# A change to a kernel

A Trainium2 kernel in Tile. Each change is traced through the code before it is run; then its result is given, and at the end why.

## The inputs

From the reference program:

~~~python
D_MODEL = 1024
BATCH = 1
SEQ = 512
DEPTH = 2
SSM_GROUP_CH = 16
SSM_GROUPS = D_MODEL // 32
SSM_WIDTH = SSM_GROUPS * SSM_GROUP_CH
SSM_STATE = 64
DT_MIN = 1e-3
DT_MAX = 1e-1
EIG_CLIP = 1e-4
HEAD_DIM = 64
ATTN_HEADS = D_MODEL // 128
ATTN_WIDTH = ATTN_HEADS * HEAD_DIM
Q_BLOCK = 128
N_IN = SSM_WIDTH + 3 * ATTN_WIDTH + ATTN_HEADS + 2 * D_MODEL
D_FF = ((8 * D_MODEL + 3 * 256 - 1) // (3 * 256)) * 256
N_MOD = 6
RMS_EPS = 1e-6
kernel_name = "hybrid_s5_fox_gated_block"
_drawn_inputs = setup_inputs
def setup_inputs(seed: int = 0) -> dict:
    key = jax.random.key(seed)
    ks = jax.random.split(key, 32)
    f32 = jnp.float32
    nrm = lambda k, shape, s: jax.random.normal(k, shape, f32) * s
    L, D, G, P, H = DEPTH, D_MODEL, SSM_GROUPS, SSM_STATE, SSM_GROUP_CH
    lam_im0 = jnp.pi * jnp.arange(P, dtype=f32)
    return {
        "x": nrm(ks[0], (BATCH, SEQ, D), 1.0),
        "c": nrm(ks[1], (BATCH, D), 1.0),
        "w_ada": nrm(ks[2], (L, D, N_MOD * D), 0.5 * D ** -0.5),
        "b_ada": nrm(ks[3], (L, N_MOD * D), 0.02),
        "g_pre_mix": 1.0 + nrm(ks[4], (L, D), 0.02),
        "g_post_mix": 1.0 + nrm(ks[5], (L, D), 0.02),
        "g_pre_ffn": 1.0 + nrm(ks[6], (L, D), 0.02),
        "g_post_ffn": 1.0 + nrm(ks[7], (L, D), 0.02),
        "w_in": nrm(ks[8], (L, D, N_IN), D ** -0.5),
        "lam_re": -0.5 + nrm(ks[9], (L, G, P), 0.01),
        "lam_im": lam_im0 + nrm(ks[10], (L, G, P), 0.01),
        "log_dt": jax.random.uniform(ks[11], (L, G), f32, math.log(DT_MIN), math.log(DT_MAX)),
        "b_re": nrm(ks[12], (L, G, P, H), (2 * H) ** -0.5),
        "b_im": nrm(ks[13], (L, G, P, H), (2 * H) ** -0.5),
        "c_re": nrm(ks[14], (L, G, H, P), (2 * P) ** -0.5),
        "c_im": nrm(ks[15], (L, G, H, P), (2 * P) ** -0.5),
        "d_skip": nrm(ks[16], (L, SSM_WIDTH), 1.0),
        "w_glu": nrm(ks[17], (L, SSM_WIDTH, SSM_WIDTH), SSM_WIDTH ** -0.5),
        "b_glu": nrm(ks[18], (L, SSM_WIDTH), 0.02),
        "b_f": jax.random.uniform(ks[19], (L, ATTN_HEADS), f32, 1.0, 5.0),
        "w_pa": nrm(ks[20], (L, SSM_WIDTH, D), SSM_WIDTH ** -0.5),
        "w_pb": nrm(ks[21], (L, ATTN_WIDTH, D), ATTN_WIDTH ** -0.5),
        "w_o": nrm(ks[22], (L, D, D), D ** -0.5),
        "w_ffn_gate": nrm(ks[23], (L, D, D_FF), D ** -0.5),
        "w_ffn_up": nrm(ks[24], (L, D, D_FF), D ** -0.5),
        "w_ffn_down": nrm(ks[25], (L, D_FF, D), D_FF ** -0.5),
    }
def setup_inputs(seed=0):
    import zlib
    import numpy as np
    out = dict(_drawn_inputs(seed))
    spreads = {}
    factors = {'g_pre_mix': 5.599,
     'g_post_mix': 6.293,
     'g_pre_ffn': 5.119,
     'g_post_ffn': 6.879,
     'lam_re': 64.0,
     'lam_im': 11.197,
     'log_dt': 15.536,
     'b_re': 20.527,
     'b_im': 20.955,
     'c_re': 20.299,
     'c_im': 18.779,
     'b_glu': 8.0}
    for name, (base, spread) in spreads.items():
        noise = np.random.default_rng([zlib.crc32(name.encode()), seed]).standard_normal(out[name].shape)
        drawn = base * np.exp(spread * noise) if base else spread * noise
        out[name] = __import__('jax').numpy.asarray(drawn.astype(out[name].dtype))
    for name, factor in factors.items():
        out[name] = (out[name] * factor).astype(out[name].dtype)
    return out
~~~

## The kernel

This version passes the check below. Parts that the changes do not touch are left out, as marked.

~~~python
import contextlib
import numpy as np
import concourse.bacc as bacc
import concourse.bass as bass
import concourse.tile as tile
from concourse import mybir
from concourse.bass_utils import run_bass_kernel_spmd
from concourse.masks import make_identity
F32 = mybir.dt.float32
F32R = mybir.dt.float32r
BF16 = mybir.dt.bfloat16
I32 = mybir.dt.int32
AF = mybir.ActivationFunctionType
ALU = mybir.AluOpType
PSUM = bass.MemoryType.PSUM
L, S, D, FF = 2, 512, 1024, 2816
KT = D // 128
FT = FF // 128
H = 8
NP = 16
ROUND = 12582912.0
VB_ADA, VG1, VG2, VG3, VG4, VBG, VBF, VD = 0, 48, 56, 64, 72, 80, 84, 85
NV = 89
class Weave:
    def __init__(self, tc):
        self.tc = tc
        self.t = 0.0
        self.side = []
    def add(self, gen, delay=0.0, lift=0):
        self.side.append([self.t + delay, gen, lift])
    def step(self, e):
        try:
            with self.tc.high_priority(offset=e[2]) if e[2] else contextlib.nullcontext():
                e[0] = self.t + next(e[1])
        except StopIteration:
            self.side.remove(e)
    def poll(self):
        for e in list(self.side):
            if e[0] <= self.t:
                self.step(e)
    def wait(self, cond):
        while not cond():
            e = min(self.side, key=lambda e: e[0])
            self.t = max(self.t, e[0])
            self.step(e)
    def run(self, jobs, look=11.0, ring=3):
        i, ahead, held, got = 0, 0.0, 0, []
        for k, (cost, (_, n), prep, body) in enumerate(jobs):
# ... lines 49 to 58 left out
def trunk(tc, a, out, dbg=None):
    nc = tc.nc
    v, g, sc, te = nc.vector, nc.gpsimd, nc.scalar, nc.tensor
    W = Weave(tc)
    def mm(o, lhsT, rhs, **kw):
        te.matmul(o, lhsT, rhs, **kw)
        n = rhs.free_size()
        if any(kw.get("tile_position", (0, 0))):
            W.t += 0.025
        else:
            W.t += n / 2400 * (1 if rhs.dtype != F32 else 2 if kw.get("is_transpose") else 4)
    with contextlib.ExitStack() as ctx:
        ctx.enter_context(tc.manual_schedule(engines={mybir.EngineType.PE}))
        cp = ctx.enter_context(tc.tile_pool(name="cp", bufs=1))
        wp = ctx.enter_context(tc.tile_pool(name="wp", bufs=2))
        bp = ctx.enter_context(tc.tile_pool(name="bp", bufs=1))
        qp = ctx.enter_context(tc.tile_pool(name="qp", bufs=11))
        tp = ctx.enter_context(tc.tile_pool(name="tp", bufs=4))
        sp = ctx.enter_context(tc.tile_pool(name="sp", bufs=4))
        pg = ctx.enter_context(tc.tile_pool(name="pg", bufs=4, space=PSUM))
        ps = ctx.enter_context(tc.tile_pool(name="ps", bufs=2, space=PSUM))
        def slot(i, dt=F32, name="b", shape=(128, 4, 512)):
            return bp.tile(list(shape), dt, tag=f"slot{i}", name=name)
        def quad(shape=(128, 2, 512), dt=F32, name="p"):
            return qp.tile(list(shape), dt, tag="quad", name=name)
        def tmp(shape=(128, 512), dt=F32, name="t"):
            return tp.tile(list(shape), dt, tag="tmp", name=name)
        def ch(name="c"):
            return tp.tile([128, 2, 256], F32, tag="ch", name=name, bufs=4)
        def half(name="f"):
            return tp.tile([128, 256], F32, tag="half", name=name, bufs=3)
        def gps(name="gp"):
            return pg.tile([128, 512], F32, tag="g", name=name)
        def mps(name="mp"):
            return ps.tile([128, 512], F32, tag="m", name=name)
        def aps(name="ap"):
            return ps.tile([128, 512], F32, tag="s", name=name)
        xT = cp.tile([128, KT, S], F32, name="xT")
        vec = cp.tile([128, L, NV], F32, name="vec")
        lam = cp.tile([128, 3, L * NP], F32, name="lam")
        cc = cp.tile([128, KT], F32, name="cc")
# ... lines 100 to 104 left out
        ident = cp.tile([128, 128], F32, name="ident")
        make_identity(nc, ident)
        ones = cp.tile([128, 32], F32, name="ones")
        g.memset(ones, 1.0)
        eye4 = cp.tile([128, 128], F32, name="eye4")
# ... lines 110 to 112 left out
        cond = cp.tile([128, KT], F32, name="cond")
        sc.activation(cond, cc, AF.Silu)
        mod = cp.tile([128, L, 48], F32, name="mod")
        modg = cp.tile([128, L, 4, 8], F32, name="modg")
        hbg = cp.tile([128, L, 4], F32, name="hbg")
        v.tensor_scalar(hbg, vec[:, :, VBG:VBG + 4], 0.5, None, ALU.mult)
        have = set()
        def derive(l, m, c0, c1):
            sl = mod[:, l, 8 * m + c0:8 * m + c1]
            def gv(at):
                return vec[:, l, at + c0:at + c1]
            if m == 1:
# ... lines 125 to 151 left out
        def ada_later(ns, pace):
            for n in ns:
                l, m = divmod(n, 6)
                for hf in range(2):
                    acc = sp.tile([128, 512], F32, tag="acc", name="acc", bufs=1)
                    for q in range(4):
                        w = wp.tile([128, 1024], F32, tag="wraw", name="aw", bufs=3)
                        nc.sync.dma_start(w, a["w_ada"][n - 2, hf, q])
                        for i in range(2):
                            kt = 2 * q + i
                            wk = w[:, 512 * i:512 * i + 512]
                            if kt == 0:
                                v.tensor_scalar(acc, wk, cond[:, 0:1], None, ALU.mult)
                            else:
                                v.scalar_tensor_tensor(acc, wk, cond[:, kt:kt + 1], acc, ALU.mult, ALU.add)
                        yield pace if q < 3 else pace + 2.0
                    p = aps("adap")
                    av = acc.rearrange("p (m j i) -> p m j i", m=4, j=4)
                    for j in range(4):
                        mm(p[32 * j:32 * j + 32, 0:128], ones, av[:, :, j, :], start=True, stop=True,
                           tile_position=(0, 32 * j))
                    tr = tmp([128, 128], name="adat")
                    v.transpose(tr, p[:, 0:128])
                    c0, c1 = 4 * hf, 4 * hf + 4
                    v.tensor_tensor(mod[:, l, 8 * m + c0:8 * m + c1],
                                    tr.rearrange("p (m r) -> p m r", r=32)[:, :, 0],
                                    vec[:, l, 8 * m + c0:8 * m + c1], ALU.add)
                    derive(l, m, c0, c1)
        def unit(src, n=1024, at=None, lo_eng=None, pin=False):
            raw = wp.tile([128, 1024], F32, tag="wraw", name="wraw", bufs=3)
            nc.sync.dma_start(raw[:, 0:n], src)
            if at is None:
                w = wp.tile([128, 2, 1024], F32R, tag="wpair", name="wpair", bufs=3)
# ... lines 185 to 192 left out
        def at_quads():
            return quad([128, 1024], F32R, "khi"), quad([128, 1024], F32R, "klo")
        def at_slot(i):
            t = slot(i, F32R, "kept", (128, 2, 1024))
            return t[:, 0], t[:, 1]
        ALL = slice(0, 512)
        HALF = (slice(0, 256), slice(256, 512))
        def gemm(p, w, xs, kts, off=0, first=True, last=True, cs=ALL):
            hi, lo = w
            n = len(kts)
            for i, kt in enumerate(kts):
                c = off + 128 * i
                xh, xl = (x[:, cs] for x in xs(kt))
                mm(p[:, cs], hi[:, c:c + 128], xh, start=(first and i == 0), stop=False)
                mm(p[:, cs], hi[:, c:c + 128], xl, start=False, stop=False)
                mm(p[:, cs], lo[:, c:c + 128], xh, start=False, stop=(last and i == n - 1))
                if cs is ALL or i % 2:
                    W.poll()
        def split_x(hi, lo, src):
            sc.copy(hi, src)
            v.tensor_tensor(lo, src, hi.bitcast(F32), ALU.subtract)
        def kpair(ts):
            return lambda kt: (ts[0][kt // 4][:, kt % 4], ts[1][kt // 4][:, kt % 4])
        H_PRIO = [300, 200, 100, 0]
        X_ENG = "vvgg"
        def rms_sums(sqs, n):
# ... lines 219 to 225 left out
            m, y, t1, t2 = (sp.tile([128, nt], F32, tag=x, name=x, bufs=2) for x in ("nm", "ny", "nt", "nu"))
            yi = sp.tile([128, nt], I32, tag="nyi", name="nyi", bufs=2)
# ... lines 228 to 240 left out
        def rms_rows(yf, n):
            y, f = yf
            q = mps("rbp")
            for t in range(n // 128):
                mm(q[:, 128 * t:128 * t + 128], y[:, t:t + 1].to_broadcast([128, 128]), ident,
                   is_transpose=True, start=True, stop=True)
            return q, f
        def rms_bcast(rows, n):
            rb = half("rb") if n == 256 else tmp(name="rb")
            sc.mul(rb, rows[0][:, 0:n], rows[1])
            return rb
        def add_sq(acc, src, k, e=None):
            n = src.shape[-1]
            if k == 0:
                sc.activation(acc, src, AF.Square)
            else:
                t = half("sqt") if n == 256 else tmp(name="sqt")
                sc.activation(t, src, AF.Square)
                (e or g).tensor_tensor(acc, acc, t, ALU.add)
        def new_h(r):
            t = [slot(i, F32R, "h") for i in r]
            return [t[0], t[2]], [t[1], t[3]]
# ... lines 263 to 288 left out
            def __init__(self, r):
                self.r, self.hs, self.made = r, None, [0, 0]
            def ready(self, hf, j=4):
                W.wait(lambda: self.made[hf] >= j)
# ... lines 293 to 338 left out
        def y_tile(l, which, ys, acc, p, m, k, cs):
            gi = 1 if which == 0 else 3
            if which:
                o = ys[m // 4][:, m % 4, cs]
                v.tensor_tensor(o, p[:, cs], o, ALU.add)
                add_sq(acc[:, cs], o, k, v if cs is not ALL else None)
                sc.activation(o, o, AF.Copy, scale=modg[:, l, gi, m:m + 1])
                return
            sc.activation(ys[m // 4][:, m % 4, cs], p[:, cs], AF.Copy, scale=modg[:, l, gi, m:m + 1])
            add_sq(acc[:, cs], p[:, cs], k, v if k > 5 else None)
        def small(name):
            return cp.tile([128, L * NP], F32, name=name)
        bank = []
        def sm():
            t, n = bank
            bank[1] = n + 1
            return t[n % 64 // 32][:, n % 32]
        def TT(x, y, op):
            o = sm()
            v.tensor_tensor(o, x, y, op)
            return o
        def TS(x, s1, op0, s2=None, op1=None):
            o = sm()
            if op1 is None:
                v.tensor_scalar(o, x, s1, None, op0)
            else:
                v.tensor_scalar(o, x, s1, s2, op0, op1)
            return o
        def STT(x, s, y, op0, op1):
            o = sm()
            v.scalar_tensor_tensor(o, x, s, y, op0, op1)
            return o
        def rnd(x, scale):
            k = TS(x, scale, ALU.mult)
            k = TS(k, ROUND, ALU.add)
            return TS(k, ROUND, ALU.subtract)
# ... lines 375 to 388 left out
        def cmul(xr, xi, yr, yi):
            re = TT(TT(xr, yr, ALU.mult), TT(xi, yi, ALU.mult), ALU.subtract)
            im = TT(TT(xr, yi, ALU.mult), TT(xi, yr, ALU.mult), ALU.add)
            return re, im
        def unitize(xr, xi):
            n = TT(TT(xr, xr, ALU.mult), TT(xi, xi, ALU.mult), ALU.add)
            f = TS(n, -0.5, ALU.mult, 1.5, ALU.add)
            return TT(xr, f, ALU.mult), TT(xi, f, ALU.mult)
        rho4 = small("rho4")
        f0 = [small("f0r"), small("f0i")]
        lpw = [cp.tile([128, L * NP, 3], F32, name=f"lpw{i}") for i in range(2)]
        lpn = [cp.tile([128, L * NP, 3], F32, name=f"lpn{i}") for i in range(2)]
        lpd = [cp.tile([128, L * NP, 4], F32, name=f"lpd{i}") for i in range(2)]
        head = cp.tile([128, 2, L * NP, 8], F32, name="head")
        phs = [[small(f"ph{k}{i}") for i in range(2)] for k in range(4)]
        def ssm_small():
            bank[:] = [[quad([128, 32, L * NP], name="bank") for _ in range(2)], 0]
            held = quad([128, 32, L * NP], name="held")
            lre = held[:, 0]
            v.tensor_scalar(lre, lam[:, 0], -1e-4, None, ALU.min)
# ... lines 409 to 428 left out
            v.tensor_copy(e, expf(ar))
            yield
            p = TS(z, 1.0 / 362880, ALU.mult)
            for c in (-1.0 / 5040, 1.0 / 120, -1.0 / 6):
# ... lines 433 to 441 left out
            v.tensor_copy(c1[1], ci)
            yield
            lp = [[lpd[i][:, :, 3 - k] for i in range(2)] for k in range(4)]
            for i in range(2):
# ... lines 446 to 450 left out
            for k in range(3):
                for i in range(2):
                    v.tensor_copy(lpw[i][:, :, k], lp[k][i])
                    v.tensor_scalar(lpn[i][:, :, k], lp[k][i], -1.0, None, ALU.mult)
            yield
            n = TT(TT(lre, lre, ALU.mult), TT(lam[:, 1], lam[:, 1], ALU.mult), ALU.add)
            inv = sm()
# ... lines 458 to 464 left out
            e2 = TT(e, e, ALU.mult)
            v.tensor_tensor(rho4, e2, e2, ALU.mult)
            cr, ci = unitize(*cmul(c1[0], c1[1], c1[0], c1[1]))
            v.memset(head[:, 0, :, 0], 1.0)
            v.memset(head[:, 1, :, 0], 0.0)
            for k in range(7):
                cr, ci = unitize(*cmul(cr, ci, cr, ci))
                if k < 3:
                    rotate(v, head, [cr, ci], 1 << k, L * NP)
                else:
                    v.tensor_copy(phs[k - 3][0], cr)
                    v.tensor_copy(phs[k - 3][1], ci)
        def rotate(e, tab, ph, n, npr):
            sh = [128, 2, npr, n]
            pb = [x.unsqueeze(1).unsqueeze(3).to_broadcast(sh) for x in ph]
            xy = quad([128, 2, 2, npr, n], name="rt")
            x, y = xy[:, 0], xy[:, 1]
            src = tab[:, :, :, 0:n]
            e.tensor_tensor(x, src, pb[0], ALU.mult)
            e.tensor_tensor(y, src, pb[1], ALU.mult)
            e.tensor_tensor(tab[:, 0, :, n:2 * n], x[:, 0], y[:, 1], ALU.subtract)
            e.tensor_tensor(tab[:, 1, :, n:2 * n], x[:, 1], y[:, 0], ALU.add)
        def ssm_quarter(l, q, st):
            ps4 = slice(NP * l + 4 * q, NP * l + 4 * q + 4)
            C = quad([128, 1024], name="C")
            bc = C[:, 0:256].rearrange("p (k a b) -> p k a b", k=4, a=4)
            b0 = C[:, 256:512].rearrange("p (k a g b) -> p k a g b", k=2, a=4, g=2)
            cxy = C[:, 512:768].rearrange("p (i k a b) -> p i k a b", i=2, k=2, a=4)
            cf = C[:, 768:896].rearrange("p (k a b) -> p k a b", k=2, a=4)
            nc.sync.dma_start(bc, a["bc"][:, l, q])
            def halves(tile, k0, k1):
                for h in range(2):
                    yield slice(64 * h, 64 * h + 64), tile[64 * h:64 * h + 64, :, k0:k1, h, :]
            def pmul(e, w, pw, pn, n, re, im, k0):
                sh = [128, 4, n, 16]
                wb = [w[:, i].unsqueeze(2).to_broadcast(sh) for i in range(2)]
                pb = [x[:, ps4].unsqueeze(3).to_broadcast(sh) for x in pw]
                qb = [x[:, ps4].unsqueeze(3).to_broadcast(sh) for x in pn]
                xy = quad([128, 4, 4, n, 16], name="pm")
                e.tensor_tensor(xy[:, 0], wb[0], pb[0], ALU.mult)
                e.tensor_tensor(xy[:, 1], wb[1], pb[1], ALU.mult)
                e.tensor_tensor(xy[:, 2], wb[0], qb[1], ALU.mult)
                e.tensor_tensor(xy[:, 3], wb[1], qb[0], ALU.mult)
                for pr, o in halves(re, k0, k0 + n):
                    e.tensor_tensor(o, xy[pr, 0], xy[pr, 1], ALU.subtract)
                for pr, o in halves(im, k0, k0 + n):
                    e.tensor_tensor(o, xy[pr, 2], xy[pr, 3], ALU.add)
            B = quad([128, 2, 4, 4, 2, 16], name="B")
            g.memset(B, 0.0)
            pmul(g, bc[:, 0:2], lpd, lpd, 4, B[:, 0], B[:, 1], 0)
            v.memset(b0, 0.0)
            for h in range(2):
                pr = slice(64 * h, 64 * h + 64)
                v.tensor_copy(b0[pr, :, :, h, :], bc[pr, 0:2])
            f = [f0[i][:, ps4].unsqueeze(1).unsqueeze(3).to_broadcast([128, 2, 4, 16]) for i in range(2)]
            v.tensor_tensor(cxy[:, 0], bc[:, 2:4], f[0], ALU.mult)
            v.tensor_tensor(cxy[:, 1], bc[:, 2:4], f[1], ALU.mult)
            v.tensor_tensor(cf[:, 0], cxy[:, 0, 0], cxy[:, 1, 1], ALU.subtract)
            v.tensor_tensor(cf[:, 1], cxy[:, 0, 1], cxy[:, 1, 0], ALU.add)
            G = quad([128, 2, 4, 4, 2, 16], name="G")
            g.memset(G, 0.0)
            pmul(v, cf, lpw, lpn, 3, G[:, 0], G[:, 1], 1)
            for h in range(2):
                pr = slice(64 * h, 64 * h + 64)
                v.tensor_copy(G[pr, 0, :, 0, h, :], cf[pr, 0])
                v.tensor_scalar(G[pr, 1, :, 0, h, :], cf[pr, 1], -1.0, None, ALU.mult)
            T = quad([128, 2, 4, 128], name="T")
            g.tensor_copy(T[:, :, :, 0:8], head[:, :, ps4])
            for k in range(4):
                rotate(g, T, [phs[k][i][:, ps4] for i in range(2)], 8 << k, 4)
            yield WAIT["b"][l]
            blt = quad([128, 2, 4, 128], name="blt")
            for i in range(2):
                p = mps("bltp")
                for j in range(4):
                    mm(p[:, 128 * j:128 * j + 128], B[:, i, j].rearrange("p a b c -> p (a b c)"),
                       ident, is_transpose=True, start=True, stop=True)
                sc.copy(blt[:, i].rearrange("p a b -> p (a b)"), p)
            yield WAIT["g"][l]
            M = quad([128, 2, 4, 128], name="M")
            g.memset(M[:, 0], 0.0)
            p = mps("mtp")
            for im in range(2):
                for j in range(4):
                    mm(p[32 * j:32 * j + 32, 0:128], b0[:, im, j].rearrange("p b c -> p (b c)"),
                       G[:, im, j].rearrange("p a b c -> p (a b c)"), start=(im == 0), stop=(im == 1),
                       tile_position=(0, 32 * j))
            row = C[:, 896:1024]
            v.scalar_tensor_tensor(row, eye4, vec[:, l, VD + q:VD + q + 1], p[:, 0:128], ALU.mult, ALU.add)
            for r in range(4):
                for j in range(4):
                    sc.copy(M[32 * r:32 * r + 32, 0, j, 32 * r:128], row[32 * j:32 * j + 32, 0:128 - 32 * r])
            while "U" not in st:
                yield 0.5
            U = st["U"]
            S_ = []
            for i in range(2):
                p = aps("sp")
                for j in range(4):
                    mm(p[:, 128 * j:128 * j + 128], blt[:, i, j], U[:, 4 * q + j], start=True, stop=True)
                S_.append(p)
            tq = [T[:, i].rearrange("p a b -> p (a b)") for i in range(2)]
            w, x = quad(name="w"), quad(name="rx")
            v.tensor_tensor(w[:, 0], S_[0], tq[0], ALU.mult)
            v.tensor_tensor(x[:, 1], S_[0], tq[1], ALU.mult)
            v.tensor_tensor(x[:, 0], S_[1], tq[1], ALU.mult)
            v.tensor_tensor(w[:, 1], S_[1], tq[0], ALU.mult)
            v.tensor_tensor(w[:, 0], w[:, 0], x[:, 0], ALU.add)
            v.tensor_tensor(w[:, 1], w[:, 1], x[:, 1], ALU.subtract)
            for i in range(2):
                for j in range(4):
                    pr = NP * l + 4 * q + j
                    o = w[:, i, 128 * j:128 * j + 128]
                    v.tensor_tensor_scan(o, rho4[:, pr:pr + 1].to_broadcast([128, 128]), o, 0.0,
                                         ALU.mult, ALU.add)
            X, x = quad([128, 2, 4, 128], name="X"), quad([128, 2, 4, 128], name="rx")
            g.memset(X[:, :, :, 0:1], 0.0)
            sv = [w[:, i].rearrange("p (a b) -> p a b", a=4)[:, :, 0:127] for i in range(2)]
            tv = [T[:, i, :, 0:127] for i in range(2)]
            Xs, xs = [X[:, i, :, 1:128] for i in range(2)], [x[:, i, :, 0:127] for i in range(2)]
            v.tensor_tensor(Xs[0], sv[0], tv[0], ALU.mult)
            v.tensor_tensor(xs[0], sv[1], tv[1], ALU.mult)
            v.tensor_tensor(Xs[0], Xs[0], xs[0], ALU.subtract)
            v.tensor_tensor(Xs[1], sv[0], tv[1], ALU.mult)
            v.tensor_tensor(xs[1], sv[1], tv[0], ALU.mult)
            v.tensor_tensor(Xs[1], Xs[1], xs[1], ALU.add)
            if q < 3:
                W.add(ssm_quarter(l, q + 1, st))
            yield WAIT["x"][l]
            p = mps("yp")
            for j in range(4):
                o = p[:, 128 * j:128 * j + 128]
                mm(o, U[:, 4 * q + j], M[:, 0, j], start=True, stop=False)
                for i in range(2):
                    mm(o, X[:, i, j], G[:, i, j].rearrange("p a b c -> p (a b c)"), start=False, stop=(i == 1))
            zn = M[:, 1].rearrange("p j (a b) -> p j a b", a=4)
            sc.activation(zn.rearrange("p j a b -> p a j b"),
                          p.rearrange("p (a j b) -> p a j b", a=4, j=4), AF.Gelu_apprx_tanh)
            yield WAIT["z"][l]
            p = mps("ztp")
            for j in range(4):
                mm(p[:, 128 * j:128 * j + 128], M[:, 1, j], ident, is_transpose=True, start=True, stop=True)
            z = st["z"]
            sc.copy(z[:, q].rearrange("p (c j) -> p j c", j=4), p.rearrange("p (j c) -> p j c", j=4))
            st["nz"] = q + 1
            if (l, q) == (0, 3):
                W.add(ada_later([2, 3, 4], 4.0))
        def u_chunks(st, un, u_slot):
            U = slot(u_slot, name="U", shape=(128, NP, 128))
            for q in range(4):
                p = mps("utp")
                for j in range(4):
                    mm(p[:, 128 * j:128 * j + 128], un[:, 4 * q + j].rearrange("p a b -> p (a b)"),
                       ident, is_transpose=True, start=True, stop=True)
                sc.copy(U[:, 4 * q:4 * q + 4].rearrange("p a b -> p (a b)"), p)
                if q < 3:
                    yield 1.2
            yield 1.5
            st["U"] = U
        jobs = []
        def job(cost, n, prep, body):
            jobs.append((cost, (n, n) if isinstance(n, int) else n, prep, body))
        def tok_part(p, w, hx, q, lhs_cols, ks=(0, 1)):
            for kk in ks:
                kt = 2 * q + kk
                wh, wl = (x[:, 512 * kk:512 * kk + 512] for x in w)
                for t in range(4):
                    xh, xl = (lhs_cols(x, t) for x in hx(kt))
                    mm(p[t], xh, wh, start=(kt == 0), stop=False)
                    mm(p[t], xh, wl, start=False, stop=False)
                    mm(p[t], xl, wh, start=False, stop=(kt == KT - 1))
                    if t % 2:
                        W.poll()
        def tok_jobs(src, st, lhs_cols, evac):
            box = []
            def body(q, w):
                if q == 0:
                    box.extend(gps("tokp") for _ in range(4))
                tok_part(box, w, st["hx"], q, lhs_cols)
                if q == 3:
                    evac(box)
            for q in range(4):
                job(5.2, 1, lambda q=q: unit(src[q]), lambda w, q=q: body(q, w))
        def chunk_cols(x, j):
            return x.rearrange("p (c j) -> p j c", j=4)[:, j]
        def u_done(st, R, p):
            un = slot(R[7], name="un", shape=(128, NP, 4, 32))
            for j in range(4):
                sc.copy(un[:, :, j], p[j].rearrange("p (a b) -> p a b", b=32))
            W.add(u_chunks(st, un, R[8]), 1.0)
        def qk_evac(st, m, p, cs):
            if m < 4:
                sc.activation(st["q"][:, m, cs], p[:, cs], AF.Copy, scale=-0.125)
            else:
                sc.copy(st["k"][:, m - 4, cs], p[:, cs])
        def qk_src(l, m):
            return a["w_q"][l, m] if m < 4 else a["w_k"][l, m - 4]
        def start_ssm(l, R, st):
            st["z"] = slot(R[9], name="z")
            st["nz"] = 0
            W.add(ssm_quarter(l, 0, st), SSMD if l == 0 else 0.0)
        def forget(l, st, fw):
            p = gps("fp")
            for kt in range(KT):
                xh, xl = st["hx"](kt)
                mm(p, fw[:, kt], xh, start=(kt == 0), stop=False)
                mm(p, fw[:, kt], xl, start=False, stop=(kt == KT - 1))
            fa, fb, fc = (tmp([8, 512], name=n) for n in ("fa", "fb", "fc"))
            sc.activation(fb, p[32:40, :], AF.Identity, bias=vec[32:40, l, VBF:VBF + 1])
            v.tensor_tensor(fa, p[0:8, :], fb, ALU.add)
# ... lines 675 to 678 left out
            v.tensor_tensor(fa, fa, fb, ALU.subtract)
            v.tensor_tensor_scan(fc, ones[0:8, 0:1].to_broadcast([8, 512]), fa, 0.0, ALU.mult, ALU.add)
            st["cum"] = tc.dram_tile([8, 512], F32, name=f"cumd{l}")
            nc.sync.dma_start(st["cum"], fc)
        def f_weights(l):
            fraw = sp.tile([128, KT, 8], F32, tag="fraw", name="fraw", bufs=1)
            nc.sync.dma_start(fraw, a["w_f"][l])
            fw = wp.tile([128, KT, 128], F32R, tag="wraw", name="fw", bufs=3)
            g.memset(fw.bitcast(F32), 0.0)
            sc.copy(fw[:, :, 0:8], fraw)
            v.tensor_tensor(fw[:, :, 32:40], fraw, fw[:, :, 0:8].bitcast(F32), ALU.subtract)
            return fw
        def attention(l, st):
# ... lines 692 to 694 left out
            def decay(hp):
                cb = cbs[hp] = [tmp(name="cb") for _ in range(2)]
                for e in range(2):
                    nc.sync.dma_start(cb[e], st["cum"][2 * hp + e:2 * hp + e + 1, :].to_broadcast([128, 512]))
# ... lines 699 to 712 left out
            def scores(hp, i):
# ... lines 714 to 728 left out
                for e in range(2):
                    s = ss[e]
                    mn, rs, rr = (sp.tile([128, 1], F32, tag=t, name=t) for t in ("mn", "rs", "rr"))
# ... lines 732 to 737 left out
            def turn(i, sx):
                n = 128 * (i + 1)
                pt = quad(name="pt")
                for e in range(2):
                    tps = mps("tps")
                    for j in range(i + 1):
                        mm(tps[:, 128 * j:128 * j + 128], sx[:, e, 128 * j:128 * j + 128], ident,
                           is_transpose=True, start=True, stop=True)
                    sc.copy(pt[:, e, 0:n], tps[:, 0:n])
                return pt
            def output(hp, i, pt):
                if i == 3:
                    ah.append(quad(dt=F32R, name="ah"))
                o = gps("ops")
                for j in range(i + 1):
                    for e in range(2):
                        h = 2 * hp + e
                        mm(o[64 * e:64 * e + 64, 0:128], vs[:, j, 64 * h:64 * h + 64],
                           pt[:, e, 128 * j:128 * j + 128], start=(j == 0), stop=(j == i),
                           tile_position=(0, 64 * e))
                cs = slice(128 * i, 128 * i + 128)
                split_x(ah[hp][:, 0, cs], ah[hp][:, 1, cs], o[:, 0:128])
# ... lines 760 to 794 left out
        def mix_jobs(l, R, st, done, nxt):
            def f_job(at):
                if at == FP[l]:
                    job(3.5, 0, lambda: f_weights(l), lambda fw: forget(l, st, fw))
            for m in range(done, 8):
                def body(w, m=m):
                    p = gps("qkp")
                    gemm(p, w, st["hx"], range(KT))
                    qk_evac(st, m, p, ALL)
                job(5.2, 1, lambda m=m: unit(qk_src(l, m)), body)
                f_job(m)
            def v_evac(p):
                st["v"] = slot(R[6], name="v")
                for t in range(4):
                    sc.copy(st["v"][:, t], p[t])
# ... lines 810 to 812 left out
            def ga_body(w, m):
                if m == 0:
                    t = slot(R[7], name="ma")
                    ma.extend(t[:, i] for i in range(4))
                if m >= 4:
                    ma.append(tp.tile([128, 512], F32, tag="ch", name="ma", bufs=4))
                p = gps("gap")
                gemm(p, w, st["hx"], range(KT))
                sc.activation(ma[m], p, AF.Tanh, scale=0.5)
# ... lines 822 to 849 left out
            def pa_body(w, m0):
                for i in range(2):
                    p = gps("pap")
                    gemm(p, w, lambda kt: (yh[kt], yl[kt]), range(4), off=512 * i)
                    o = ma[m0 + i]
                    v.scalar_tensor_tensor(o, o, 1.0, p, ALU.add, ALU.mult)
                if m0 == 6:
                    st["pa"] = True
            sgs = []
            def gb_body(w, m):
                if m % 4 == 0:
                    t = slot(R[8 + m // 4], name="sg")
                    sgs.extend(t[:, i] for i in range(4))
                p = gps("gbp")
                gemm(p, w, st["hx"], range(KT))
                sc.activation(sgs[m], p, AF.Tanh, scale=0.5)
# ... lines 866 to 889 left out
            def wo_end(p, hf, m, k, end):
                y_tile(l, 0, o_st["y"], o_st["acc"], p, m, k, HALF[hf])
                if end:
                    W.add(finish(l, 0, o_st["y"], o_st["acc"], hf, nxt), WAIT["y"][0])
            def wo_four(ws):
                W.wait(lambda: (l, 2) in have)
                o_st["y"] = [slot(R[4 + i], name="y") for i in range(2)]
                o_st["acc"] = tmp(name="sq")
                p = [gps("wop") for _ in range(4)]
                for k0, k1 in ((0, 6), (6, 8)):
                    for m in range(4):
                        o_st[m] = ws[m]
                        gemm(p[m], [x[:, 128 * k0:] for x in ws[m]], kpair(ms), range(k0, k1),
                             first=(k0 == 0), last=(k1 == KT), cs=HALF[0])
                for m in range(4):
                    wo_end(p[m], 0, m, m, False)
            def wo_body(w, hf, m, k, end):
                if hf == 0:
                    o_st[m] = w
                p = gps("wop")
                gemm(p, o_st[m], kpair(ms), range(KT), cs=HALF[hf])
                wo_end(p, hf, m, k, end)
            def wo_unit(m):
                return unit(a["w_o"][l, m], at=at_slot(R[{0: 6, 2: 8, 5: 7, 6: 9}[m]]) if m in (0, 2, 5, 6) else at_quads(),
                            lo_eng=eng[LO_O[m]])
            job(10.4, 0, lambda: [wo_unit(m) for m in range(4)], wo_four)
            for m in range(4, 8):
                job(2.6, 0, lambda m=m: wo_unit(m), lambda w, m=m: wo_body(w, 0, m, m, m == 7))
            for k, m in enumerate((1, 0, 5, 3, 2, 6, 4, 7)):
                job(2.6, 0, None, lambda _, k=k, m=m: wo_body(None, 1, m, k, k == 7))
        def ffn_jobs(l, R, prev, nxt):
            act = {}
            def hx(kt):
                return kpair(prev.hs)(kt)
            def new_act(f):
                if f == 4 or f >= 16:
                    act[f] = quad(dt=F32R, name="act")
                    return
                n = f if f < 4 else f - 1 if f < 8 else f - 8
                if n % 2 == 0:
                    t = slot(R[n // 2], F32R, "act", (128, 2, 2, 512))
                    act[f], act[f + 1] = t[:, 0], t[:, 1]
            def silu(pa, cs):
                t = tmp([128, cs.stop - cs.start], name="sil")
                sc.activation(t, pa[:, cs], AF.Silu)
                return t
            def joined(f, t, pb, cs):
                t2 = tmp([128, cs.stop - cs.start], name="actf")
                v.tensor_tensor(t2, t, pb[:, cs], ALU.mult)
                split_x(act[f][:, 0, cs], act[f][:, 1, cs], t2)
            kept = {}
            def pair_first(ws, hf):
                cs = HALF[hf]
                if hf == 0:
                    kept[0], kept[1] = ws[0:2], ws[2:4]
                    for f in range(4):
                        new_act(f)
                p = [[gps("gtp"), gps("upp")] for f in range(2)]
                for j in range(4):
                    prev.ready(hf, j + 1)
                    for f in range(2):
                        for i in range(2):
                            kts = range(2 * j, 2 * j + 2)
                            gemm(p[f][i], [x[:, 256 * j:] for x in kept[f][i]], hx, kts, first=(j == 0),
                                 last=(j == 3), cs=cs)
                    W.poll()
                for f in range(2):
                    joined(f, silu(p[f][0], cs), p[f][1], cs)
            def one(f, ws, cs):
                pa = gps("gtp")
                gemm(pa, ws[0], hx, range(KT), cs=cs)
                t = silu(pa, cs)
                pb = gps("upp")
                gemm(pb, ws[1], hx, range(KT), cs=cs)
                joined(f, t, pb, cs)
            def kept_one(f, ws, hf):
                if hf == 0:
                    kept[f] = ws
                    if f == 4:
                        new_act(f)
                one(f, kept[f], HALF[hf])
            def gu(f, at):
                return [unit(a[w][l, f], at=at[i]() if at[i] else None, lo_eng=eng[LO_F[f][i]])
                        for i, w in enumerate(("w_gate", "w_up"))]
            def in_r(i):
                return lambda: at_slot(R[i])
            job(10.4, (1, 0), lambda: gu(0, [at_quads, at_quads]) + gu(1, [at_quads, None]), lambda ws: pair_first(ws, 0))
            job(5.2, (2, 0), lambda: gu(4, [None, None]), lambda ws: kept_one(4, ws, 0))
            job(5.2, 0, lambda: gu(2, [at_quads, at_quads]), lambda ws: kept_one(2, ws, 0))
            job(5.2, 0, lambda: gu(3, [in_r(2), in_r(3)]), lambda ws: kept_one(3, ws, 0))
            job(10.4, (0, 1), None, lambda _: pair_first(None, 1))
            job(5.2, (0, 2), None, lambda _: kept_one(4, None, 1))
            job(5.2, 0, None, lambda _: kept_one(2, None, 1))
            job(5.2, 0, None, lambda _: kept_one(3, None, 1))
            box = {}
            def gate(w, f):
                p = gps("gtp")
                gemm(p, w, hx, range(KT))
                box[f] = silu(p, ALL)
                if f == 6 and l == 0:
                    W.add(ada_later(range(5, 12), 3.6))
            def up(w, f):
                new_act(f)
                p = gps("upp")
                gemm(p, w, hx, range(KT))
                joined(f, box.pop(f), p, ALL)
            d_st = {}
            def ax(kt):
                return act[kt][:, 0], act[kt][:, 1]
            def d_unit(m, k0, k1, at=None):
                return unit(a["w_down"][l, m, :, 128 * k0:128 * k1], 128 * (k1 - k0), at=at)
            def down_first(w, m):
                if m == 0:
                    d_st["y"] = [slot(R[4 + j], name="y") for j in range(2)]
                p = gps("dnp")
                gemm(p, w, ax, range(8))
                sc.copy(d_st["y"][m // 4][:, m % 4], p)
            for f in range(5, FT):
                job(5.2, 1, lambda f=f: unit(a["w_gate"][l, f]), lambda w, f=f: gate(w, f))
# ... lines 1009 to 1013 left out
            def down(w, m, i, k, cs):
                if (m, i) == (0, 0):
                    W.wait(lambda: (l, 5) in have)
                    d_st["acc"] = tmp(name="sq")
                if i == 0:
                    box["p"] = gps("dnp")
                k0, k1 = cuts[i]
                gemm(box["p"], w, ax, range(k0, k1), first=(i == 0), last=(i == 1), cs=cs)
                if i == 1:
                    y_tile(l, 1, d_st["y"], d_st["acc"], box["p"], m, k, cs)
# ... lines 1024 to 1027 left out
            def half_down(w, hf, m, i, end):
                if hf == 0:
                    dk[m, i] = w
                down(dk[m, i], m, i, m, HALF[hf])
                if end:
                    W.add(finish(l, 1, d_st["y"], d_st["acc"], hf, nxt), WAIT["y"][1])
            def kept_at(m, i):
                return at_slot(R[2 * m - 2 + i]) if m < 6 else at_quads() if m == 6 else None
            for hf in range(2):
                for m in range(4, KT):
                    for i in range(2):
                        job(2.3, (hf == 0, hf) if m == 7 else 0,
                            None if hf else lambda m=m, i=i: d_unit(m, *cuts[i], at=kept_at(m, i)),
                            lambda w, hf=hf, m=m, i=i: half_down(w, hf, m, i, (m, i) == (7, 1)))
        def first_jobs(l, R, prev, st):
            kept = {}
            def first4(ws, hf):
                cs = HALF[hf]
                if hf == 0:
                    st["q"] = slot(R[4], name="q")
                    for m in range(4):
                        kept[m] = ws[m]
                p = [gps("qkp") for _ in range(4)]
                for j in range(4):
                    prev.ready(hf, j + 1)
                    for m in range(4):
                        gemm(p[m], [x[:, 256 * j:] for x in kept[m]], st["hx"], range(2 * j, 2 * j + 2),
                             first=(j == 0), last=(j == 3), cs=cs)
                for m in range(4):
                    qk_evac(st, m, p[m], cs)
            def body(w, hf, m):
                if (hf, m) == (0, 4):
                    st["k"] = slot(R[5], name="k")
                if hf == 0:
                    kept[m] = w
                p = gps("qkp")
                gemm(p, kept[m], st["hx"], range(KT), cs=HALF[hf])
                qk_evac(st, m, p, HALF[hf])
            def w_unit(m):
                return unit(qk_src(l, m), at=at_slot(R[m]) if m > 5 else None if m == 2 else at_quads(), lo_eng=eng[LO_Q[m]])
            for hf in range(2):
                job(10.4, ((1, 0), (0, 1))[hf], None if hf else lambda: [w_unit(m) for m in range(4)],
# ... lines 1070 to 1073 left out
            tok_jobs(a["w_u"][l], st, chunk_cols, lambda p: u_done(st, R, p))
        WARM = [40, 20, 0, 0, 0]
        SSMQ = [1, 1, 0, 2]
        smalls = ssm_small()
        ACQ = 0
        FP = [3, 34]
        ORD = [0, 0, 0]
        eng = {"g": g, "v": v}
        LO_F = ["gv", "gv", "gg", "gg", "vv"]
        LO_O = "vgvgvvvg"
        LO_Q = "gggggggg"
        NXT = 0
        SSMD = 25.0
        w_next = None
        WAIT = {"h": (8.0, 8.0), "y": (2.0, 2.0), "f": (8.0, 8.0), "b": (13.0, 14.0), "g": (2.0, 2.0), "x": (13.0, 13.0),
                "z": (5.0, 6.0), "s": (4.2, 4.2), "t": (5.0, 5.6), "o": (2.6, 2.6), "m": (3.0, 3.0), "n": (2.5, 2.5)}
        R = list(range(10))
        st = {}
        def warm(n):
            if n:
                p = mps("warm")
                for _ in range(n):
                    mm(p[:, 0:128], ident, ident, start=True, stop=True)
        warm(WARM[0])
        acc = [tmp(name="sq") for _ in range(2)]
        for k in range(KT):
            e = k % 2
            t = acc[e] if k < 2 else tmp(name="sqt")
            if e and k < 7:
                v.tensor_tensor(t, xT[:, k], xT[:, k], ALU.mult)
            else:
# ... lines 1105 to 1114 left out
        for q in range(4):
# ... lines 1116 to 1119 left out
            if q < ACQ:
                w = w_next or unit(a["w_u"][0, q], lo_eng=g)
                with tc.issue_after(ic):
                    w_next = unit(a["w_u"][0, q + 1], lo_eng=g)
            else:
                w = w_next or unit(a["w_u"][0, q], lo_eng=g)
                w_next = None
            warm(WARM[q + 1])
            if q < 3 and ORD[q] == 0:
                ada_first(q + 1)
            tok_part(pu, w, st["hx"], q, chunk_cols, (0,))
            if q < 3 and ORD[q] == 1:
                ada_first(q + 1)
            tok_part(pu, w, st["hx"], q, chunk_cols, (1,))
# ... lines 1134 to 1137 left out
        for l in range(L):
# ... lines 1139 to 1146 left out
            R = R[6:10] + R[0:6]
        W.run(jobs)
        W.wait(lambda: not W.side)
def pack(inp):
    f = {k: np.asarray(x) for k, x in inp.items()}
    o = {}
    def tiles(w):
        l, k, m = w.shape
        w = w.reshape(l, k // 128, 128, m // 128, 128).transpose(0, 3, 2, 1, 4)
        return np.ascontiguousarray(w.reshape(l, m // 128, 128, k))
    def pairs(w):
        t = tiles(w)
        l, m, p, k = t.shape
        t = t.reshape(l, m // 2, 2, p, k).transpose(0, 1, 3, 2, 4)
        return np.ascontiguousarray(t.reshape(l, m // 2, p, 2 * k))
    def wide(w):
        w = w.reshape(L, 4, 2, 128, 512).transpose(0, 1, 3, 2, 4)
        return np.ascontiguousarray(w.reshape(L, 4, 128, 1024))
# ... lines 1165 to 1186 left out
    vec = np.zeros((128, L, NV), np.float32)
    def cols(at, w):
        n = w.shape[1] // 128
        vec[:, :, at:at + n] = w.reshape(L, n, 128).transpose(2, 0, 1)
# ... lines 1191 to 1199 left out
    def gs(w):
        w = w.reshape((L, NP, 2, 64) + w.shape[3:])
        w = np.moveaxis(w, (2, 3), (0, 1))
        return w.reshape((128,) + w.shape[2:])
# ... lines 1204 to 1210 left out
def kernel(**inputs):
# ... lines 1212 to 1214 left out
    for name, arr in packed.items():
        arrays[f"in_{name}_dram"] = arr
        args[name] = nc.dram_tensor(f"in_{name}_dram", arr.shape, mybir.dt.from_np(arr.dtype),
                                    kind="ExternalInput").ap()
    out = nc.dram_tensor("out_0_dram", (128, KT, S), F32, kind="ExternalOutput").ap()
# ... lines 1220 to 1225 left out
~~~

## The check

Each version is built for the chip and then run in the instruction-level simulator with its race detector on. The run must end, and the outputs must be finite and agree with the reference within bounds. A version can fail by a data race, a semaphore race, a deadlock, NaN or inf, wrong values, a read of memory that it has not written, or a refusal by the build. The simulator fills memory that was never written with NaN and refuses most reads of bytes that still belong to an earlier tile. Tile gives a tile its slot at its first write; tiles of one tag take their slots in the order in which the code first writes them, while other ready work may be reordered; a deadlock over slots is found when the kernel is built.

## Change 1, to the kernel above

~~~diff
--- before.py
+++ after.py
@@ -484,7 +484,7 @@
             e.tensor_tensor(y, src, pb[1], ALU.mult)
             e.tensor_tensor(tab[:, 0, :, n:2 * n], x[:, 0], y[:, 1], ALU.subtract)
             e.tensor_tensor(tab[:, 1, :, n:2 * n], x[:, 1], y[:, 0], ALU.add)
-        def ssm_quarter(l, q, st):
+        def ssm_consts(l, q):
             ps4 = slice(NP * l + 4 * q, NP * l + 4 * q + 4)
             C = quad([128, 1024], name="C")
             bc = C[:, 0:256].rearrange("p (k a b) -> p k a b", k=4, a=4)
@@ -554,6 +554,30 @@
             for r in range(4):
                 for j in range(4):
                     sc.copy(M[32 * r:32 * r + 32, 0, j, 32 * r:128], row[32 * j:32 * j + 32, 0:128 - 32 * r])
+            sc.copy(M[:, 1], rho4[:, ps4].unsqueeze(2).to_broadcast([128, 4, 128]))
+            g.memset(M[:, 1, :, 0:1], 0.0)
+            return blt, G, T, M
+        saved = []
+        def ssm_ahead(l):
+            for q in range(4):
+                kept = yield from ssm_consts(l, q)
+                at = tc.dram_tile([4, 128, 1024], F32, name=f"ssm{q}")
+                for i, t in enumerate(kept):
+                    g.dma_start(at[i], t.rearrange("p a b c d e -> p (a b c d e)" if i == 1 else "p a b c -> p (a b c)"))
+                saved.append(at)
+                yield WAIT["a"]
+        def ssm_load(q):
+            t = [quad([128, 2, 4, 4, 2, 16] if i == 1 else [128, 2, 4, 128], name=n)
+                 for i, n in enumerate(("blt", "G", "T", "M"))]
+            for i in (0, 2, 3, 1):
+                nc.sync.dma_start(t[i].rearrange("p a b c d e -> p (a b c d e)" if i == 1 else "p a b c -> p (a b c)"),
+                                  saved[q][i])
+            return t
+        def ssm_quarter(l, q, st):
+            if l == 0:
+                blt, G, T, M = yield from ssm_consts(l, q)
+            else:
+                blt, G, T, M = st.pop("ssm", None) or ssm_load(q)
             while "U" not in st:
                 yield 0.5
             U = st["U"]
@@ -571,12 +595,11 @@
             v.tensor_tensor(w[:, 1], S_[1], tq[0], ALU.mult)
             v.tensor_tensor(w[:, 0], w[:, 0], x[:, 0], ALU.add)
             v.tensor_tensor(w[:, 1], w[:, 1], x[:, 1], ALU.subtract)
+            rho = M[:, 1].rearrange("p a b -> p (a b)")
             for i in range(2):
-                for j in range(4):
-                    pr = NP * l + 4 * q + j
-                    o = w[:, i, 128 * j:128 * j + 128]
-                    v.tensor_tensor_scan(o, rho4[:, pr:pr + 1].to_broadcast([128, 128]), o, 0.0,
-                                         ALU.mult, ALU.add)
+                v.tensor_tensor_scan(w[:, i], rho, w[:, i], 0.0, ALU.mult, ALU.add)
+            if l and q < 3:
+                st["ssm"] = ssm_load(q + 1)
             X, x = quad([128, 2, 4, 128], name="X"), quad([128, 2, 4, 128], name="rx")
             g.memset(X[:, :, :, 0:1], 0.0)
             sv = [w[:, i].rearrange("p (a b) -> p a b", a=4)[:, :, 0:127] for i in range(2)]
@@ -986,6 +1009,8 @@
                 p = gps("gtp")
                 gemm(p, w, hx, range(KT))
                 box[f] = silu(p, ALL)
+                if f == 5 and l == 0:
+                    W.add(ssm_ahead(1))
                 if f == 6 and l == 0:
                     W.add(ada_later(range(5, 12), 3.6))
             def up(w, f):
@@ -1086,7 +1111,8 @@
         SSMD = 25.0
         w_next = None
         WAIT = {"h": (8.0, 8.0), "y": (2.0, 2.0), "f": (8.0, 8.0), "b": (13.0, 14.0), "g": (2.0, 2.0), "x": (13.0, 13.0),
-                "z": (5.0, 6.0), "s": (4.2, 4.2), "t": (5.0, 5.6), "o": (2.6, 2.6), "m": (3.0, 3.0), "n": (2.5, 2.5)}
+                "z": (5.0, 6.0), "s": (4.2, 4.2), "t": (5.0, 5.6), "o": (2.6, 2.6), "m": (3.0, 3.0), "n": (2.5, 2.5),
+                "a": 4.0}
         R = list(range(10))
         st = {}
         def warm(n):
~~~

### Trace

1. The hunks in order.
   - `ssm_quarter` splits. `ssm_consts(l, q)` keeps C, B, G, T, blt, M (tag `quad`, 4 KiB slots, `bufs=11`). It also fills `M[:, 1]` with rho and zeroes column 0 of each j.
   - `ssm_ahead` stores four tiles per quarter to DRAM `ssm{q}`, [4, 128, 1024]. `ssm_load` reads them into four new quads.
   - `ssm_quarter` at l=1 takes `st.pop("ssm", None) or ssm_load(q)`.
   - Eight scans become two over 512 columns, and `ssm_load(q + 1)` is inserted before X.
   - `gate` adds `ssm_ahead(1)` at f=5, l=0. `WAIT` gains `"a": 4.0`.

2. The scan. `rho = M[:, 1]` as "p (a b)" is [128, 512], and `w[:, i]` is [128, 512]. At columns 0, 128, 256 and 384 the multiplier is 0, so the state becomes the w element alone. The old scans began each block with 0.0, giving rho*0 + w, the same value. At column 127 the multiplier is rho4 of pair j=0, as before. The values agree.

3. Who writes `M[:, 1]`? `sc.copy(M[:, 1], ...)` covers [128, 4, 128]. `rho4[:, ps4].unsqueeze(2)` is [128, 4, 1], broadcast to match. The gpsimd memset follows on overlapping bytes, a tracked write after write. Later the Gelu writes `zn` over rho, after both scans have read it; that tracked overlap closes the reuse.

4. Are all stored bytes written? G is memset whole, and `M[:, 0]` is memset whole. T gets 0:8 and then rotations of 8, 16, 32 and 64 up to 128. blt gets 512 columns for each i. Each is 1024 fp32 per partition; the 6-D rearrange at i=1 matches G, and the 4-D one matches the rest. `at[i]` is [128, 1024]. No NaN source and no shape refusal.

5. Is `saved[q]` filled before layer 1 asks? `ssm_ahead` starts at f=5. One quarter yields `WAIT["b"][1]` = 14, `WAIT["g"][1]` = 2 and `WAIT["a"]` = 4, hence 20; four take about 80. Gates and ups 5..21 are 34 gemms of 24 × 512/2400 = 5.1 each, about 174. The list is full in time. Quads: act 16 is created at least 112 later, after the last store is emitted, so act 4 and the generator share 11 slots with room. The left-out jobs lines can only lengthen this count.

6. Quad slots in layer 1, quarter 0, once `st["U"]` is set. The first load gives blt0, T0, M0, G0; then w0 and an rx. The S matmuls free blt0 and the first rx goes after the subtract. The load of quarter 1 adds blt1, T1, M1, G1: live are G0, T0, M0, w0 and four, making 8. X0 and the second rx make 10. After the X arithmetic T0, w0 and rx0 are free. The generator then runs `W.add(ssm_quarter(l, q + 1, st))` and `yield WAIT["x"][l]`, 13. Live over the yield: G0, M0, X0, blt1, T1, M1, G1, seven.

7. When does quarter 1 run? Formerly the next quarter yielded `WAIT["b"]` and `WAIT["g"]`, 14 + 2 = 16, more than 13, so the yp matmuls of quarter q preceded its S matmuls. At l=1 both yields are gone. `while "U" not in st` is false, so nothing yields before S. `W.add` has delay 0, so the next `W.poll()` runs quarter 1. It adds quarter 2 the same way, which adds quarter 3. Each costs about 8 × 128 × 4/2400 = 1.7 in S matmuls, plus the gap to a poll, about 0.64 for a full-width group. Quarter 3's S matmuls are therefore emitted around 5 to 7, before quarter 0's `mps("yp")` at 13.

8. Does quarter 1 fit beside quarter 0?
   - S1 frees blt1; w1 and rx are taken and rx is freed. Live: G0, M0, X0, G1, T1, M1, w1, seven.
   - `ssm_load(2)` adds blt2, T2, M2, G2: 11.
   - `X` of quarter 1 is the twelfth. S2 on TensorE needs only U, blt2 and the two "s" tiles, whose readers precede; it frees blt2, so X1 gets a slot. That is 11 again.
   - The second `rx` of quarter 1 is the twelfth once more.

9. Which of the eleven can be freed before that rx is first written? T1 and w1 are read by `v.tensor_tensor(xs[0], sv[1], tv[1], ALU.mult)`, which writes rx itself, and by later lines. X1 and G1, M1 are read by quarter 1's yp, later still. T2 is read in quarter 2's X stage, and M2, G2 in its yp; quarter 2's w comes after rx1 in the tag's order. G0, M0, X0 are read by quarter 0's yp matmuls, whose operands are all ready.

10. Could those yp0 matmuls run first? The pool is under `tc.manual_schedule(engines={mybir.EngineType.PE})`, so TensorE keeps the emitted order: S2, S3, then yp0. S3 reads `blt` of quarter 3, a quad from `ssm_load(3)`, first written after rx1, w2 and the rest. So rx1 waits for yp0, yp0 is behind S3, S3 waits for blt3, and blt3 stands behind rx1. The cycle closes. The Trainium skill's TensorE page says matmuls start and complete in program order, with only LDWEIGHTS pulled ahead, so the engine offers no escape either.

11. Does anything widen the room? Layer 0 keeps its yields through `yield from ssm_consts`, so it is safe. Attention's `pt` and `ah` quads can only add live tiles. The interior of attention and the place that calls `start_ssm` for l=1 are left out, but neither inserts a yield between quarters. DRAM store and load order is a tracked dependency on `at`, so no race is met earlier.

12. Weighing: arithmetic, shapes and initialisation close. The slot cycle of steps 8 to 10 follows from tag order and emitted TensorE order, on every schedule of the other engines. The forecast is a deadlock over `quad` slots in layer 1's quarter 1, to be found while the kernel is built.

Verdict before the run: it deadlocks (chance of passing: 10 in 100).

### Result

The version deadlocked.

~~~text
DeadlockException: Deadlock detected!
Tile wpair_8951 (needed by I-8952, InstTensorCopy from kernel.py::187) is waiting for a slot of tag 'wpair' (without tag= or offset=, a tile's tag is its name) of pool 'wp' (bufs=3); all of that tag's slots are held by wpair_8627, wpair_8685, wpair_8854.
Tile rx_8772 (needed by I-8775, InstTensorTensor from kernel.py::609) is waiting for a slot of tag 'quad' of pool 'qp' (bufs=11); all of that tag's slots are held by G_8498, G_8721, G_8764, M_8500, M_8723, M_8766, T_8722, T_8765, X_8728, X_8771, w_8753.
Tile wraw_9058 (needed by I-9059, InstDMACopy from kernel.py::182) is waiting for a slot of tag 'wraw' (without tag= or offset=, a tile's tag is its name) of pool 'wp' (bufs=3); all of that tag's slots are held by wraw_8949, wraw_8995, wraw_9027.
If the tiles on a line above must be live at the same time, raise bufs= for their tag or give some of them another tag.
  line 1246, in kernel: with tile.TileContext(nc) as tc:
~~~

## Trying a fix

Steps 7 to 10 found it: `rx_8772` at kernel.py::609 is quarter 1's second rx; `quad`'s eleven holders are G/M/X of quarter 0, G/T/M/X/w of quarter 1, G/T/M of quarter 2. Missing are layer 1's two yields; the prefetch before `X` worsens it.

~~~diff
--- before.py
+++ after.py
@@ -578,5 +578,7 @@
                 blt, G, T, M = yield from ssm_consts(l, q)
             else:
-                blt, G, T, M = st.pop("ssm", None) or ssm_load(q)
+                blt, G, T, M = ssm_load(q)
+                yield WAIT["b"][l]
+                yield WAIT["g"][l]
             while "U" not in st:
                 yield 0.5
@@ -599,6 +601,4 @@
             for i in range(2):
                 v.tensor_tensor_scan(w[:, i], rho, w[:, i], 0.0, ALU.mult, ALU.add)
-            if l and q < 3:
-                st["ssm"] = ssm_load(q + 1)
             X, x = quad([128, 2, 4, 128], name="X"), quad([128, 2, 4, 128], name="rx")
             g.memset(X[:, :, :, 0:1], 0.0)
~~~

The yields put S of quarter q+1 at 16 or later, after yp of quarter q at 13, so G and X are released. The load, still 16 ahead of use, now follows the X stage: at most M of the previous quarter, G, M, X and four loaded tiles, eight; the X stage itself holds seven. The old kernel needed about ten here. Left-out attention quads, or numbers not yet reached by any run, remain the risk. Chance of passing: 85 in 100.

The patched version passed the check.

The patched version passed and was not run on a chip. It cures the fault: layer 1's S matmuls again follow the previous quarter's `yp`. It gives up the load before the X stage and the early S matmuls. That this prefetch "worsens it" was not tested alone. With the yields and the prefetch kept, the tiles of the quarters alone count eleven, which just fits if no other `quad` tile is live. The quads of the left-out attention lines are not in that count, and that version was not run, so moving the load adds room and is not proven necessary.

## Why change 1 failed

A consumer that would free slots must not stand, on an engine kept in emitted order, behind work that needs those slots. The order comes from `manual_schedule`; the order in which a tag's tiles are first written is stated with the check. Before the change, in layer 1, the yields of 14 + 2 = 16 against 13 put each `yp` before the next quarter's S matmuls.

On a chip. The build stops while the instructions are being ordered, so no program exists and nothing reaches a chip.

On a chip. The build stops while the instructions are being ordered, so no program exists and nothing reaches a chip.

The trace in hindsight. The forecast of a deadlock was right, and steps 8 to 10 decided it: the predicted tiles match the message's list, and the stopped tile is the second rx of quarter 1. The comparison in step 7, 16 against 13, holds. Step 11 leaned on left-out lines of attention and of the place that starts layer 1; the message shows no attention tile among the holders of `quad`. The patched version keeps the 512-column scans and the save and load through DRAM, and its pass bears out steps 2 to 5 for this check.

To carry over. When a change removes or shortens the yields of a generator that queues its successor, re-time its matmuls against the waiting consumer's, and count the slots of the shared tag that stay live until that consumer is emitted on a manually ordered engine.
